# A change to a kernel

A Trainium2 kernel in Tile. Each change is traced through the code before it is run; then its result is given, and at the end why.

## The inputs

From the reference program:

~~~python
D_MODEL = 1024
BATCH = 1
SEQ = 512
DEPTH = 2
HEAD_DIM = 64
ATTN_Q_HEADS = D_MODEL // (2 * HEAD_DIM)
ATTN_KV_HEADS = max(1, ATTN_Q_HEADS // 4)
RET_HEADS = D_MODEL // (2 * HEAD_DIM)
ATTN_WIDTH = ATTN_Q_HEADS * HEAD_DIM
KV_WIDTH = ATTN_KV_HEADS * HEAD_DIM
RET_WIDTH = RET_HEADS * HEAD_DIM
MIX_WIDTH = ATTN_WIDTH + RET_WIDTH
IN_SPLITS = (ATTN_WIDTH,
             ATTN_WIDTH + KV_WIDTH,
             ATTN_WIDTH + 2 * KV_WIDTH,
             ATTN_WIDTH + 2 * KV_WIDTH + RET_WIDTH,
             ATTN_WIDTH + 2 * KV_WIDTH + 2 * RET_WIDTH,
             ATTN_WIDTH + 2 * KV_WIDTH + 3 * RET_WIDTH)
IN_WIDTH = ATTN_WIDTH + 2 * KV_WIDTH + 4 * RET_WIDTH
WINDOW = 128
ATTN_BLOCK = 128
RET_CHUNK = 128
ROPE_THETA = 10000.0
RET_THETA = 10000.0
D_FF = ((8 * D_MODEL // 3 + 127) // 128) * 128
LN_EPS = 1e-5
GN_EPS = 1e-6
DEEPNORM_ALPHA = (2 * DEPTH) ** 0.25
DEEPNORM_BETA = (8 * DEPTH) ** -0.25
_drawn_inputs = setup_inputs
def setup_inputs(seed: int = 0) -> dict:
    key = jax.random.key(seed)
    ks = jax.random.split(key, 16)
    f32 = jnp.float32
    x = jax.random.normal(ks[0], (BATCH, SEQ, D_MODEL), f32)
    col_scale = jnp.concatenate([
        jnp.ones((ATTN_WIDTH + KV_WIDTH,), f32),
        jnp.full((KV_WIDTH,), DEEPNORM_BETA, f32),
        jnp.ones((2 * RET_WIDTH,), f32),
        jnp.full((RET_WIDTH,), DEEPNORM_BETA, f32),
        jnp.ones((RET_WIDTH,), f32)])
    w_in = jax.random.normal(ks[1], (DEPTH, D_MODEL, IN_WIDTH), f32) * (D_MODEL ** -0.5) * col_scale
    w_out = jax.random.normal(ks[2], (DEPTH, MIX_WIDTH, D_MODEL), f32) * (MIX_WIDTH ** -0.5) * DEEPNORM_BETA
    attn_sinks = 0.5 * jax.random.normal(ks[3], (DEPTH, ATTN_Q_HEADS), f32)
    ffn1_w_gu = jax.random.normal(ks[4], (DEPTH, D_MODEL, 2 * D_FF), f32) * (D_MODEL ** -0.5) * DEEPNORM_BETA
    ffn1_w_down = jax.random.normal(ks[5], (DEPTH, D_FF, D_MODEL), f32) * (D_FF ** -0.5) * DEEPNORM_BETA
    ffn2_w_gu = jax.random.normal(ks[6], (DEPTH, D_MODEL, 2 * D_FF), f32) * (D_MODEL ** -0.5) * DEEPNORM_BETA
    ffn2_w_down = jax.random.normal(ks[7], (DEPTH, D_FF, D_MODEL), f32) * (D_FF ** -0.5) * DEEPNORM_BETA
    ln1_g = 1.0 + 0.02 * jax.random.normal(ks[8], (DEPTH, D_MODEL), f32)
    ln1_b = 0.02 * jax.random.normal(ks[9], (DEPTH, D_MODEL), f32)
    ln2_g = 1.0 + 0.02 * jax.random.normal(ks[10], (DEPTH, D_MODEL), f32)
    ln2_b = 0.02 * jax.random.normal(ks[11], (DEPTH, D_MODEL), f32)
    ln3_g = 1.0 + 0.02 * jax.random.normal(ks[12], (DEPTH, D_MODEL), f32)
    ln3_b = 0.02 * jax.random.normal(ks[13], (DEPTH, D_MODEL), f32)
    return {"x": x, "w_in": w_in, "w_out": w_out, "attn_sinks": attn_sinks,
            "ffn1_w_gu": ffn1_w_gu, "ffn1_w_down": ffn1_w_down,
            "ffn2_w_gu": ffn2_w_gu, "ffn2_w_down": ffn2_w_down,
            "ln1_g": ln1_g, "ln1_b": ln1_b, "ln2_g": ln2_g, "ln2_b": ln2_b,
            "ln3_g": ln3_g, "ln3_b": ln3_b}
def setup_inputs(seed=0):
    import zlib
    import numpy as np
    out = dict(_drawn_inputs(seed))
    spreads = {}
    factors = {}
    for name, (base, spread) in spreads.items():
        noise = np.random.default_rng([zlib.crc32(name.encode()), seed]).standard_normal(out[name].shape)
        drawn = base * np.exp(spread * noise) if base else spread * noise
        out[name] = __import__('jax').numpy.asarray(drawn.astype(out[name].dtype))
    for name, factor in factors.items():
        out[name] = (out[name] * factor).astype(out[name].dtype)
    return out
~~~

## The kernel

This version passes the check below.

~~~python
import math
from contextlib import ExitStack
import concourse.bass as bass
from concourse import mybir
from concourse.masks import make_identity
F32 = mybir.dt.float32
F32R = mybir.dt.float32r
AF = mybir.ActivationFunctionType
ALU = mybir.AluOpType
AX = mybir.AxisListType
PSUM = bass.MemoryType.PSUM
DEPTH = 2
SEQ = 512
D = 1024
DFF = 2816
P = 128
KC = D // P
NFP = DFF // 256
NF = DFF // P
NT = SEQ // P
HD = 64
ALPHA = (2 * DEPTH) ** 0.25
LN_EPS = 1e-5
GN_EPS = 1e-6
SCALE = HD ** -0.5
TAIL = 4
SEVEN = (2, 3, 4, 5, 6, 7, 8, 9, 10)
UBUFS = 6
LOOK = 6
DELAY = (4, 3, 9, 9)
QA, KA, VA, QR, KR, VR, GR = 0, 512, 640, 768, 1280, 1792, 2304
NOSYNC = mybir.DependencyInfo(mybir.DependencyClass.NoSync, mybir.DependencyReason.DATA)
class Weights:
    def __init__(self, T, items):
        self.T, self.items = T, items
        self.emitted = self.taken = self.out = 0
        self.ready = []
        self.raws, self.nraw = {}, 0
    def pump(self):
        while self.emitted < len(self.items) and self.emitted < self.taken + LOOK:
            raw, load, pool, cut = self.items[self.emitted]
            if pool is None and self.out >= UBUFS:
                return
            self.load(raw, load)
            if pool is None:
                self.out += 1
                hi, lo = self.T.units()
            else:
                hi, lo = pool()
            self.ready.append(cut(self.raws[raw], hi, lo))
            self.emitted += 1
            for r2, l2, _, _ in self.items[self.emitted :]:
                if r2 != raw:
                    self.load(r2, l2)
                    break
    def load(self, raw, fn):
        if raw not in self.raws:
            self.raws[raw] = fn()
    def take(self):
        self.out += 1
        return self.T.units()
    def get(self):
        self.pump()
        self.taken += 1
        return self.ready.pop(0)
    def done(self, n=1):
        self.out -= n
        self.pump()
class Trunk:
    def __init__(self, tc, ctx):
        self.tc, self.nc = tc, tc.nc
        self.n = 0
        self.now = 0
        self.tasks = []
        nc = self.nc
        self.base = ctx.enter_context(tc.tile_pool(name="base", bufs=1))
        self.rawp = ctx.enter_context(tc.tile_pool(name="rawp", bufs=2))
        self.unit = ctx.enter_context(tc.tile_pool(name="unit", bufs=UBUFS))
        self.small = ctx.enter_context(tc.tile_pool(name="small", bufs=4))
        self.psum = ctx.enter_context(tc.tile_pool(name="psum", bufs=8, space=PSUM))
        self.ident = self.base.tile([P, P], F32, name="ident")
        make_identity(nc, self.ident)
        self.mhalf = self.base.tile([P, 8], F32, name="mhalf")
        nc.vector.memset(self.mhalf, -0.5)
        self.xh = self.base.tile([P, KC, SEQ], F32R, name="xh")
        self.xl = self.base.tile([P, KC, SEQ], F32R, name="xl")
        self.Y = self.base.tile([P, NT, D], F32, name="Y")
    def spawn(self, gen, delay=0):
        task = [self.now + delay, gen]
        self.tasks.append(task)
        return task
    def run(self, task):
        w = next(task[1], None)
        if w is None:
            self.tasks.remove(task)
            return False
        task[0] = self.now + w
        return True
    def step(self):
        self.now += 1
        for task in list(self.tasks):
            while task in self.tasks and task[0] <= self.now:
                self.run(task)
    def finish(self, tasks):
        for task in tasks:
            while task in self.tasks:
                self.run(task)
    def nm(self, s):
        self.n += 1
        return f"{s}_{self.n}"
    def ps(self):
        return self.psum.tile([P, 512], F32, tag="ps", name=self.nm("ps"))
    def raw(self):
        return self.rawp.tile([P, 2048], F32, tag="raw", name=self.nm("raw"))
    def units(self, pool=None, tag="u", bufs=None):
        pool = pool or self.unit
        kw = {} if bufs is None else {"bufs": bufs}
        hi = pool.tile([P, 1024], F32R, tag=tag + "h", name=self.nm("uh"), **kw)
        lo = pool.tile([P, 1024], F32R, tag=tag + "l", name=self.nm("ul"), **kw)
        return hi, lo
    def split(self, hi, lo, src):
        self.nc.scalar.copy(hi, src)
        self.nc.vector.tensor_sub(lo, src, hi.bitcast(F32))
    def mm3(self, out, a, b, start, stop):
        (ah, al), (bh, bl) = a, b
        mm = self.nc.tensor.matmul
        mm(out, ah, bh, start=start, stop=False)
        mm(out, ah, bl, start=False, stop=False)
        mm(out, al, bh, start=False, stop=stop)
    def chain(self, ins, prev):
        if prev is not None:
            self.tc.add_manual_dep(ins.ins, prev.ins.name, NOSYNC, reason="bank order")
        return ins
    def cols_item(self, w, c0, key):
        def load():
            v = self.raw().rearrange("p (k c) -> p k c", k=KC)
            self.nc.sync.dma_start(v, w[:, c0 : c0 + 256].rearrange("(k p) c -> p k c", p=P))
            return v
        def cut(c):
            def go(v, hi, lo):
                hv, lv = (t.rearrange("p (k c) -> p k c", k=KC) for t in (hi, lo))
                self.split(hv, lv, v[:, :, c * P : (c + 1) * P])
                return hv, lv
            return go
        return [(key, load, None, cut(c)) for c in range(2)]
    def pair_item(self, w, c0, key):
        load = self.cols_item(w, c0, key)[0][1]
        def cut(c):
            def go(v, hi, lo):
                r = v[:, :, c * P : (c + 1) * P].rearrange("p k (h i e) -> p k h i e", h=2, e=2)
                h5, l5 = (t.rearrange("p (k h e i) -> p k h e i", k=KC, h=2, e=2) for t in (hi, lo))
                for e in range(2):
                    self.split(h5[:, :, :, e, :], l5[:, :, :, e, :], r[:, :, :, :, e])
                return [t.rearrange("p (k c) -> p k c", k=KC) for t in (hi, lo)]
            return go
        return [(key, load, None, cut(c)) for c in range(2)]
    def heads_item(self, w, cp, key):
        def load():
            v = self.raw().rearrange("p (k v e) -> p k v e", k=KC, v=2)
            for kv in range(2):
                c0 = QA + kv * 256 + cp * P
                self.nc.sync.dma_start(v[:, :, kv, :], w[:, c0 : c0 + P].rearrange("(k p) c -> p k c", p=P))
            return v
        def cut(c):
            def go(v, hi, lo):
                h4, l4 = (t.rearrange("p (k v e) -> p k v e", k=KC, v=2) for t in (hi, lo))
                self.split(h4, l4, v[:, :, :, c * HD : (c + 1) * HD])
                return [t.rearrange("p (k c) -> p k c", k=KC) for t in (hi, lo)]
            return go
        return [(key, load, None, cut(c)) for c in range(2)]
    def wide_item(self, w, c0, kh, key):
        def load():
            v = self.raw().rearrange("p (k c) -> p k c", k=4)
            self.nc.sync.dma_start(v, w[kh * 512 : (kh + 1) * 512, c0 : c0 + 512].rearrange("(k p) c -> p k c", p=P))
            return v
        def cut(j):
            def go(v, hi, lo):
                hv, lv = (t.rearrange("p (k c) -> p k c", k=2) for t in (hi, lo))
                self.split(hv, lv, v[:, 2 * j : 2 * j + 2, :])
                return hv, lv
            return go
        return [(key, load, None, cut(j)) for j in range(2)]
    def rows_item(self, w, r0, key, pools, heads=False):
        def load():
            v = self.raw().rearrange("p (c n) -> p c n", c=2)
            if heads:
                for kv in range(2):
                    q0 = kv * 256 + r0 // 2
                    self.nc.sync.dma_start(v[kv * HD : (kv + 1) * HD],
                                           w[q0 : q0 + P, :].rearrange("(c p) n -> p c n", p=HD))
            else:
                self.nc.sync.dma_start(v, w[r0 : r0 + 256, :].rearrange("(c p) n -> p c n", p=P))
            return v
        def cut(c):
            def go(v, hi, lo):
                self.split(hi, lo, v[:, c, :])
                return hi, lo
            return go
        return [(key, load, pools[c], cut(c)) for c in range(2)]
    def seven_items(self, a, u):
        sums = {}
        def blocks(v):
            h = KC // 2
            return v[:, :h, :P], v[:, h:, :P], v[:, :h, P:], v[:, h:, P:]
        def wide(t):
            return t.rearrange("p (k c) -> p k c", k=KC)
        def first(v, hi, lo):
            hv, lv = wide(hi), wide(lo)
            self.split(hv, lv, v[:, :, :P])
            return hv, lv
        def s12(q):
            def go(v, hi, lo):
                s = sums[q] = self.gpool.tile([P, 4, KC // 2, P], F32, tag="S", name=self.nm("S"), bufs=2)
                a11, a12, a21, a22 = blocks(v)
                self.nc.vector.tensor_add(s[:, 0], a21, a22)
                self.nc.vector.tensor_sub(s[:, 1], s[:, 0], a11)
                hv, lv = wide(hi), wide(lo)
                self.split(hv, lv, s[:, 0:2].rearrange("p s k c -> p (s k) c"))
                return hv, lv
            return go
        def s34(q):
            def go(v, hi, lo):
                s = sums[q]
                a11, a12, a21, a22 = blocks(v)
                self.nc.vector.tensor_sub(s[:, 2], a11, a21)
                self.nc.vector.tensor_sub(s[:, 3], a12, s[:, 1])
                hv, lv = wide(hi), wide(lo)
                self.split(hv, lv, s[:, 2:4].rearrange("p s k c -> p (s k) c"))
                return hv, lv
            return go
        def last(v, hi, lo):
            hv, lv = wide(hi), wide(lo)
            for i, r in enumerate((self.W.raws[a[0][0]], v)):
                ks = slice(i * (KC // 2), (i + 1) * (KC // 2))
                self.split(hv[:, ks], lv[:, ks], blocks(r)[3])
            return hv, lv
        (ka, la, _, _), (ku, lu, _, _) = a[0], u[0]
        return [(ka, la, None, first), (ka, la, None, s12(0)), (ka, la, None, s34(0)), (ku, lu, None, last),
                (ku, lu, None, first), (ku, lu, None, s12(1)), (ku, lu, None, s34(1))]
    def ffn_items(self, gu, down, key):
        items = []
        for fp in range(NFP):
            a = self.cols_item(gu, fp * 256, (key, "a", fp))
            u = self.cols_item(gu, DFF + fp * 256, (key, "u", fp))
            items += self.seven_items(a, u) if fp in SEVEN else a + u
        for fp in range(NFP):
            late = [self.tail_units if fp * 2 + c >= NF - TAIL else None for c in range(2)]
            items += self.rows_item(down, fp * 256, (key, "d", fp), late)
        return items
    def mix_items(self, w_in, w_out, key):
        items = self.cols_item(w_in, KA, (key, "kv"))
        for cp in range(2):
            items += self.heads_item(w_in, cp, (key, "q", cp))
        for kh in range(2):
            items += self.wide_item(w_in, VR, kh, (key, "vr", kh))
        for pp in range(2):
            k = self.pair_item(w_in, KR + pp * 256, (key, "kr", pp))
            q = self.pair_item(w_in, QR + pp * 256, (key, "qr", pp))
            items += k + q
        for kh in range(2):
            items += self.wide_item(w_in, GR, kh, (key, "gr", kh))
        for j in range(4):
            items += self.rows_item(w_out, j * 256, (key, "o", j), [self.out_units if j < 2 else None] * 2, j < 2)
        return items
    def proj(self, out, u, t0, t1):
        hv, lv = u
        for k in range(KC):
            self.mm3(out, (hv[:, k, :], lv[:, k, :]),
                     (self.xh[:, k, t0:t1], self.xl[:, k, t0:t1]), k == 0, k == KC - 1)
            if k == KC - 1 or (k == KC // 2 - 1 and t1 - t0 == SEQ):
                yield
    def projs(self, *args):
        for _ in self.proj(*args):
            self.step()
    def proj_tok(self, out, us, t):
        ts = slice(t * P, (t + 1) * P)
        for k in range(KC):
            hv, lv = us[k // 2]
            self.mm3(out, (self.xh[:, k, ts], self.xl[:, k, ts]), (hv[:, k % 2, :], lv[:, k % 2, :]),
                     k == 0, k == KC - 1)
            if k % 4 == 3:
                self.step()
    def to_xT(self, src, t, c0, dst=None):
        nc = self.nc
        xh, xl = dst or (self.xh, self.xl)
        b = self.ps()
        for c in range(4):
            nc.tensor.transpose(b[:, c * P : (c + 1) * P], src[:, c * P : (c + 1) * P], self.ident)
        bv = b.rearrange("p (c t) -> p c t", c=4)
        ts = slice(t * P, (t + 1) * P)
        self.split(xh[:, c0 : c0 + 4, ts], xl[:, c0 : c0 + 4, ts], bv)
    def y_to_xT(self, t):
        self.to_xT(self.Y[:, t, :512], t, 0)
        self.to_xT(self.Y[:, t, 512:], t, 4)
        yield 0
    def load_ln(self, pool, g, b, tag="ln"):
        gb = pool.tile([P, 2, D], F32, tag=tag, name=self.nm("ln"))
        self.nc.sync.dma_start(gb[:, 0, :], g.partition_broadcast(P))
        self.nc.sync.dma_start(gb[:, 1, :], b.partition_broadcast(P))
        return gb[:, 0, :], gb[:, 1, :]
    def norm(self, t, halves, gb, out=None, delay=4):
        nc = self.nc
        g, b = gb
        y = self.Y[:, t, :]
        st = self.small.tile([P, 2, 6], F32, tag="st", name=self.nm("st"))
        for h in range(2):
            hs = slice(h * 512, (h + 1) * 512)
            nc.vector.scalar_tensor_tensor(out=y[:, hs], in0=y[:, hs], scalar=ALPHA, in1=halves[h],
                                           op0=ALU.mult, op1=ALU.add)
            nc.vector.bn_stats(out=st[:, h, :], in_=y[:, hs])
        mv = self.small.tile([P, 2], F32, tag="mv", name=self.nm("mv"))
        nc.vector.bn_aggr(out=mv, in_=st)
        ve = self.small.tile([P, 1], F32, tag="ve", name=self.nm("ve"))
        nc.vector.tensor_scalar_add(ve, mv[:, 1:2], LN_EPS)
        rs = self.small.tile([P, 1], F32, tag="rs", name=self.nm("rs"))
        nc.gpsimd.tensor_tensor(out=rs, in0=ve, in1=self.mhalf[:, 0:1], op=ALU.pow)
        nc.vector.scalar_tensor_tensor(out=y, in0=y, scalar=mv[:, 0:1], in1=g, op0=ALU.subtract, op1=ALU.mult)
        parts = [slice(0, D)] if out is None else [slice(0, 512), slice(512, D)]
        for hs in parts:
            nc.vector.scalar_tensor_tensor(out=y[:, hs], in0=y[:, hs], scalar=rs, in1=b[:, hs],
                                           op0=ALU.mult, op1=ALU.add)
            if out is not None:
                nc.sync.dma_start(out[t * P : (t + 1) * P, hs], y[:, hs])
        if out is None:
            self.pend.append(self.spawn(self.y_to_xT(t), delay))
    def tail_units(self):
        return self.units(self.fpool, "tl", TAIL)
    def ffn(self, g, b, out=None):
        nc, tc, W = self.nc, self.tc, self.W
        with ExitStack() as ctx:
            hpool = ctx.enter_context(tc.tile_pool(name=self.nm("ffnh"), bufs=1))
            gctx = ExitStack()
            gp = self.gpool = gctx.enter_context(tc.tile_pool(name=self.nm("ffng"), bufs=1))
            hT = hpool.tile([P, NF, SEQ], F32, name=self.nm("hT"))
            H = KC // 2
            Th = gp.tile([P, 4, H, 256], F32R, name=self.nm("Th"))
            Tl = gp.tile([P, 4, H, 256], F32R, name=self.nm("Tl"))
            def sums_of_x():
                x = hT[:, NF - KC :, :]
                B = [[x[:, i * H : (i + 1) * H, j * 256 : (j + 1) * 256] for j in range(2)] for i in range(2)]
                for i in range(2):
                    ks = slice(i * H, (i + 1) * H)
                    for j in range(2):
                        ts = slice(j * 256, (j + 1) * 256)
                        nc.vector.tensor_add(B[i][j], self.xh[:, ks, ts].bitcast(F32), self.xl[:, ks, ts].bitcast(F32))
                        yield 1
                for i, (dst, p_, q_) in enumerate(((B[0][0], B[0][1], B[0][0]), (B[0][1], B[1][1], B[0][1]),
                                                   (B[1][1], B[1][1], B[0][0]), (B[1][0], B[1][0], B[1][1]))):
                    nc.vector.tensor_sub(dst, p_, q_)
                    self.split(Th[:, i], Tl[:, i], dst)
                    yield 1
            def product(out, u, ui, b):
                for k in range(H):
                    self.mm3(out, (u[0][:, ui * H + k, :], u[1][:, ui * H + k, :]),
                             (b[0][:, k, :], b[1][:, k, :]), k == 0, k == H - 1)
            def xb(i, j):
                return [v[:, i * H : (i + 1) * H, j * 256 : (j + 1) * 256] for v in (self.xh, self.xl)]
            def tb(i):
                return Th[:, i], Tl[:, i]
            T1, T3, T2, T4 = (tb(i) for i in range(4))
            def seven(u0, getu, q, u22):
                w, x, y, z = (self.ps() for _ in range(4))
                lo, hi = slice(0, 256), slice(256, 512)
                C = gp.tile([P, 5, 256], F32, tag="C", name=self.nm("C"), bufs=2)
                p1 = gp.tile([P, 256], F32, tag="p1", name=self.nm("p1"), bufs=2)
                t = gp.tile([P, 512], F32, tag="t2", name=self.nm("t2"), bufs=2)
                two = lambda v: v.rearrange("p (b c) -> p b c", b=2)
                product(w[:, lo], u0, 0, xb(0, 0))
                nc.scalar.copy(p1, w[:, lo])
                product(x[:, hi], u0, 1, xb(1, 0))
                W.done()
                self.step()
                us = getu()
                product(y[:, lo], us, 0, T1)
                product(x[:, lo], us, 1, T2)
                W.done()
                self.step()
                nc.vector.tensor_add(C[:, 0:2], p1[:, None, :].to_broadcast([P, 2, 256]), two(x))
                us = getu()
                product(y[:, hi], us, 0, T3)
                nc.vector.tensor_add(two(t), C[:, 0:1, :].to_broadcast([P, 2, 256]), two(y))
                product(z[:, lo], us, 1, xb(1, 1))
                W.done()
                self.step()
                nc.vector.tensor_add(C[:, 4], t[:, hi], y[:, lo])
                u22 = u22 or getu()
                product(z[:, hi], u22, q, T4)
                self.step()
                nc.vector.tensor_add(C[:, 2:4], two(t), two(z))
                return C[:, 1:5].rearrange("p b c -> p (b c)"), u22
            def glu7(fp):
                a, u22 = seven(W.get(), W.get, 0, None)
                nc.scalar.activation(a, a, AF.Silu)
                u, _ = seven(W.get(), W.get, 1, u22)
                W.done()
                nc.vector.scalar_tensor_tensor(out=hT[:, 2 * fp : 2 * fp + 2, :].rearrange("p f t -> p (f t)"), in0=u,
                                               scalar=0.5, in1=a, op0=ALU.mult, op1=ALU.mult)
            def gate(f, a, u, t0, t1):
                sa = gp.tile([P, 512], F32, tag="t2", name=self.nm("t2"), bufs=2)
                nc.scalar.activation(sa[:, : t1 - t0], a[:, : t1 - t0], AF.Silu)
                nc.vector.scalar_tensor_tensor(out=hT[:, f, t0:t1], in0=u[:, : t1 - t0], scalar=0.5,
                                               in1=sa[:, : t1 - t0], op0=ALU.mult, op1=ALU.mult)
            def glu(au, f, t0, t1):
                a, u = self.ps(), self.ps()
                self.projs(a[:, : t1 - t0], au[0], t0, t1)
                self.projs(u[:, : t1 - t0], au[1], t0, t1)
                gate(f, a, u, t0, t1)
            for fp in range(NFP):
                if fp == 0:
                    us = [W.get() for _ in range(6)]
                    au = [(us[0], us[2]), (us[1], us[3])]
                    self.finish(self.pend[:2])
                    more = []
                    for t0 in (0, 256):
                        for c in range(2):
                            glu(au[c], c, t0, t0 + 256)
                            if t0:
                                W.done(2)
                        self.finish(self.pend[2:])
                        if not t0:
                            xs = self.spawn(sums_of_x(), 1)
                        self.pend = []
                        more.append(self.ps())
                        self.projs(more[-1][:, :256], us[4], t0, t0 + 256)
                    W.done()
                    continue
                if fp == 1:
                    a1, u0 = us[5], W.get()
                    for i in range(2):
                        t0 = i * 256
                        u = self.ps()
                        self.projs(u[:, :256], u0, t0, t0 + 256)
                        gate(2, more[i], u, t0, t0 + 256)
                    W.done()
                    u1 = W.get()
                    glu((a1, u1), 3, 0, SEQ)
                    W.done(2)
                    continue
                if fp == NFP - 1:
                    early = W.take()
                    hv = [v.rearrange("p (f t) -> p f t", f=2) for v in early]
                    self.split(hv[0], hv[1], hT[:, 0:2, :])
                if fp in SEVEN:
                    self.finish([xs])
                    glu7(fp)
                    continue
                a0, a1, u0 = W.get(), W.get(), W.get()
                glu((a0, u0), fp * 2, 0, SEQ)
                W.done(2)
                u1 = W.get()
                glu((a1, u1), fp * 2 + 1, 0, SEQ)
                W.done(2)
            gctx.close()
            pool = self.fpool = ctx.enter_context(tc.tile_pool(name=self.nm("ffnd"), bufs=1))
            acc = [[self.ps() for _ in range(2)] for _ in range(NT)]
            def halves():
                for f in range(2):
                    yield hv[0][:, f, :], hv[1][:, f, :]
                for f in range(2, NF):
                    hh = pool.tile([P, 512], F32R, tag="hh", name=self.nm("hh"), bufs=TAIL)
                    hl = pool.tile([P, 512], F32R, tag="hl", name=self.nm("hl"), bufs=TAIL)
                    self.split(hh, hl, hT[:, f, :])
                    yield hh, hl
            def down(f, u, h, t, q):
                ts = slice(t * P, (t + 1) * P)
                hs = slice(q * 512, (q + 1) * 512)
                self.mm3(acc[t][q], (h[0][:, ts], h[1][:, ts]), (u[0][:, hs], u[1][:, hs]), f == 0, f == NF - 1)
            split = halves()
            ahead = [next(split), next(split)]
            for f in range(NF - TAIL):
                if f == NF // 3:
                    gb = self.load_ln(pool, g, b)
                u, h = W.get(), ahead.pop(0)
                ahead.append(next(split))
                for t in range(NT):
                    for q in range(2):
                        down(f, u, h, t, q)
                    if t % 2:
                        self.step()
                W.done(2 if f == 1 else 1)
            ahead += list(split)
            us = [W.get() for _ in range(TAIL)]
            self.pend = []
            for t in range(NT):
                for q in range(2):
                    for i in range(TAIL):
                        down(NF - TAIL + i, us[i], ahead[i], t, q)
                    self.step()
                self.norm(t, acc[t], gb, out, DELAY[t])
    def big(self, shape, dt=F32):
        return self.mpool.tile(shape, dt, tag="t4k", name=self.nm("b"), bufs=8)
    def out_units(self):
        return self.big([P, 1024], F32R), self.big([P, 1024], F32R)
    def tmp(self, tag, bufs, dt=F32):
        return self.cpool.tile([P, 512], dt, tag=tag, name=self.nm(tag), bufs=bufs)
    def mixer(self, sinks, cst, g, b):
        nc, tc, W = self.nc, self.tc, self.W
        with ExitStack() as ctx:
            cp = self.cpool = ctx.enter_context(tc.tile_pool(name=self.nm("mixc"), bufs=1))
            pool = self.mpool = ctx.enter_context(tc.tile_pool(name=self.nm("mix"), bufs=1))
            self.c = {}
            c = self.c
            def const(name, tag=None):
                ap = cst[name]
                c[name] = cp.tile(list(ap.shape), F32, tag=tag or name, name=self.nm(name))
                nc.sync.dma_start(c[name], ap)
            const("ropeC", "cos")
            const("ropeS", "sin")
            for name in ("band", "causal", "diag", "rsc"):
                const(name)
            sk = c["sk"] = cp.tile([P, 8], F32, name=self.nm("sk"))
            nc.sync.dma_start(sk, sinks.partition_broadcast(P))
            c["nsk"] = cp.tile([P, 8], F32, name=self.nm("nsk"))
            nc.vector.tensor_scalar_mul(c["nsk"], sk, -1.0)
            self.kT = [self.tmp("qk", 6, F32R) for _ in range(2)]
            vaT = self.tmp("rr", 7)
            va = self.va = [cp.tile([P, 2, NT, P], F32R, name=self.nm("va")) for _ in range(2)]
            self.qT = [[self.big([P, 2, SEQ], F32R) for _ in range(2)] for _ in range(2)]
            for v in va:
                for kv in range(2):
                    nc.gpsimd.memset(v[:, kv, :, (1 - kv) * HD : (2 - kv) * HD].bitcast(F32), 0.0)
            self.O = pool.tile([P, NT, 512], F32, name=self.nm("O"))
            yah = pool.tile([P, 4, SEQ], F32R, name=self.nm("yah"))
            yal = pool.tile([P, 4, SEQ], F32R, name=self.nm("yal"))
            self.ya = (yah, yal)
            vr = self.vr = pool.tile([P, NT, 512], F32, tag="vr", name=self.nm("vr"))
            def emit_T(kind, u, t0, t1):
                n = t1 - t0
                b_ = self.ps()
                self.projs(b_[:, :n], u, t0, t1)
                C, S = c["ropeC"][:, t0:t1], c["ropeS"][:, t0:t1]
                if kind == "v":
                    nc.scalar.copy(vaT[:, t0:t1], b_[:, :n])
                    return
                r_ = self.tmp("rr", 7)
                self.rotate(r_[:, :n], b_, C, S, n)
                if kind == "k":
                    hi, lo = (x[:, t0:t1] for x in self.kT)
                else:
                    hi, lo = (x[:, kind % 2, t0:t1] for x in self.qT[kind // 2])
                self.split(hi, lo, r_[:, :n])
            first = [(kind, W.get()) for kind in ("k", "v", 0, 1, 2)]
            self.finish(self.pend[:2])
            for kind, u in first:
                if kind in (1, 2):
                    self.finish([self.pend[1 + kind]])
                emit_T(kind, u, 0, 256)
            self.pend = []
            for kind, u in first:
                emit_T(kind, u, 256, SEQ)
                W.done()
            emit_T(3, W.get(), 0, SEQ)
            W.done()
            const("retC", "cos")
            const("retS", "sin")
            b_ = self.ps()
            for n in range(NT):
                nc.tensor.transpose(b_[:, n * P : (n + 1) * P], vaT[:, n * P : (n + 1) * P], self.ident)
            for kv in range(2):
                cs = slice(kv * HD, (kv + 1) * HD)
                self.split(va[0][:, kv, :, cs], va[1][:, kv, :, cs], b_.rearrange("p (n c) -> p n c", n=NT)[:, :, cs])
            att, ret = [], []
            us = [W.get() for _ in range(4)]
            for t in range(NT):
                acc = self.ps()
                self.proj_tok(acc, us, t)
                if t == 0:
                    for n in range(NT):
                        rec = {}
                        for kv in range(2):
                            att.append(self.spawn(self.attention(n, kv, rec), 2 * (2 * n + kv)))
                nc.scalar.copy(vr[:, t, :], acc)
            W.done(4)
            for pp in range(2):
                kq = [[None, None], [None, None]]
                for i in range(2):
                    for cc in range(2):
                        b_ = self.ps()
                        self.projs(b_, W.get(), 0, SEQ)
                        W.done()
                        dst = self.tmp("qk", 6)
                        self.rotate(dst, b_, c["retC"], c["retS"], SEQ)
                        kq[cc][i] = dst
                        if i:
                            ret.append(self.spawn(self.retention(pp * 2 + cc, kq[cc][1], kq[cc][0]), 2))
            us = [W.get() for _ in range(4)]
            gates = []
            for t in range(NT):
                acc = self.ps()
                self.proj_tok(acc, us, t)
                sg = self.tmp("rr", 7)
                nc.scalar.activation(sg, acc, AF.Silu)
                gates.append(sg)
                if t == 2:
                    self.finish(att)
                    self.finish(ret)
                    gb = self.load_ln(pool, g, b, "vr")
            W.done(4)
            def gated(t):
                nc.vector.tensor_mul(gates[t], gates[t], self.O[:, t, :])
                yield 0
                self.to_xT(gates[t], t, 0)
            gd = [self.spawn(gated(0), 0)]
            self.finish(gd)
            gd = [None] + [self.spawn(gated(t), 4 * (t - 1) + 1) for t in range(1, NT)]
            wo = [W.get() for _ in range(8)]
            self.pend = []
            for t in range(NT):
                acc = [self.ps() for _ in range(2)]
                ts = slice(t * P, (t + 1) * P)
                for j in range(8):
                    if j == 4 and t:
                        self.finish([gd[t]])
                    yh, yl = self.ya if j < 4 else (self.xh, self.xl)
                    cc = j % 4
                    for h in range(2):
                        hs = slice(h * 512, (h + 1) * 512)
                        self.mm3(acc[h], (yh[:, cc, ts], yl[:, cc, ts]), (wo[j][0][:, hs], wo[j][1][:, hs]),
                                 j == 0, j == 7)
                    if j % 2:
                        self.step()
                self.norm(t, acc, gb)
            W.done(4)
    def rotate(self, dst, src, C, S, n):
        nc = self.nc
        sw = self.tmp("sw", 2)
        for q in range(4):
            o = q ^ 1
            nc.scalar.copy(sw[q * 32 : q * 32 + 32, :n], src[o * 32 : o * 32 + 32, :n])
        nc.vector.tensor_mul(dst, src[:, :n], C)
        nc.gpsimd.tensor_mul(sw[:, :n], sw[:, :n], S)
        nc.vector.tensor_add(dst, dst, sw[:, :n])
    def attention(self, n, kv, rec):
        nc = self.nc
        c = self.c
        k0 = max(n - 1, 0) * P
        nk = (n + 1) * P - k0
        nb = nk // P
        ns = slice(n * P, (n + 1) * P)
        pr = slice(kv * HD, (kv + 1) * HD)
        hs = slice(kv * 4, kv * 4 + 4)
        den = self.small.tile([P, 4], F32, tag="den", name=self.nm("den"))
        s = self.big([P, 4, 2 * P])
        for c2 in range(2):
            sb = self.ps().rearrange("p (c k) -> p c k", c=2)
            q, k = self.qT[c2], self.kT
            for cc in range(2):
                self.mm3(sb[:, cc, :nk], (q[0][pr, cc, ns], q[1][pr, cc, ns]),
                         (k[0][pr, k0 : k0 + nk], k[1][pr, k0 : k0 + nk]), True, True)
            nc.vector.tensor_tensor(out=s[:, c2 * 2 : c2 * 2 + 2, :nk], in0=sb[:, :, :nk],
                                    in1=c["band"][:, None, 2 * P - nk :].to_broadcast([P, 2, nk]), op=ALU.min)
        m = self.small.tile([P, 4], F32, tag="m", name=self.nm("m"))
        nc.vector.tensor_reduce(out=m, in_=s[:, :, :nk], op=ALU.max, axis=AX.X)
        nc.vector.scalar_tensor_tensor(out=m, in0=m, scalar=-SCALE, in1=c["nsk"][:, hs], op0=ALU.mult, op1=ALU.min)
        es = self.small.tile([P, 4], F32, tag="es", name=self.nm("es"))
        nc.vector.tensor_add(es, m, c["sk"][:, hs])
        for cc in range(4):
            nc.scalar.activation(s[:, cc, :nk], s[:, cc, :nk], AF.Exp, bias=m[:, cc : cc + 1], scale=SCALE,
                                 accum_out=den[:, cc : cc + 1])
        nc.scalar.activation(es, es, AF.Exp)
        nc.vector.tensor_add(den, den, es)
        nc.vector.reciprocal(den, den)
        for cc in range(4):
            nc.scalar.activation(s[:, cc, :nk], s[:, cc, :nk], AF.Copy, scale=den[:, cc : cc + 1])
        yield 3
        pT = [self.big([P, 2, 512], F32R) for _ in range(2)]
        for kb in range(nb):
            tb = self.ps()
            for cc in range(4):
                nc.tensor.transpose(tb[:, cc * P : (cc + 1) * P], s[:, cc, kb * P : (kb + 1) * P], self.ident)
            self.split(pT[0][:, kb, :], pT[1][:, kb, :], tb)
        yield 1
        if kv == 0:
            rec["yb"] = self.ps()
        yb = rec["yb"]
        for kb in range(nb):
            blk = n - nb + 1 + kb
            self.mm3(yb, (self.va[0][:, kv, blk, :], self.va[1][:, kv, blk, :]), (pT[0][:, kb, :], pT[1][:, kb, :]),
                     kv == 0 and kb == 0, kv == 1 and kb == nb - 1)
        if kv == 1:
            self.split(self.ya[0][:, :, ns], self.ya[1][:, :, ns], yb.rearrange("p (c q) -> p c q", c=4))
    def retention(self, p, qT, kT):
        nc = self.nc
        c, vr, O = self.c, self.vr, self.O
        cj, wk, wq, g128 = (c["rsc"][:, i, :] for i in range(4))
        hp = slice(2 * p, 2 * p + 2)
        ST = []
        for h in range(2):
            pr = slice(h * HD, (h + 1) * HD)
            sb = self.ps()
            for n in range(NT):
                ns = slice(n * P, (n + 1) * P)
                nc.tensor.matmul(sb[:, ns], kT[pr, ns], qT[pr, ns], start=True, stop=True)
            st = self.tmp("rr", 7).rearrange("p (n i) -> p n i", n=NT)
            nc.vector.scalar_tensor_tensor(out=st, in0=sb.rearrange("p (n i) -> p n i", n=NT),
                                           scalar=cj[:, 2 * p + h : 2 * p + h + 1],
                                           in1=c["causal"][:, None, :].to_broadcast([P, NT, P]),
                                           op0=ALU.mult, op1=ALU.mult)
            ST.append(st)
        kb = self.ps()
        for n in range(NT - 1):
            ns = slice(n * P, (n + 1) * P)
            nc.tensor.transpose(kb[:, ns], kT[:, ns], self.ident)
        N3 = (NT - 1) * P
        kw = self.tmp("rr", 7)[:, :N3]
        nc.vector.tensor_tensor(out=kw.rearrange("p (n h e) -> p n h e", n=NT - 1, h=2),
                                in0=kb[:, :N3].rearrange("p (n h e) -> p n h e", n=NT - 1, h=2),
                                in1=wk[:, None, hp, None].to_broadcast([P, NT - 1, 2, HD]), op=ALU.mult)
        yield 1
        kvb = self.ps()
        for n in range(NT - 1):
            ns = slice(n * P, (n + 1) * P)
            nc.tensor.matmul(kvb[:, ns], kw[:, ns], vr[:, n, p * P : (p + 1) * P], start=True, stop=True)
        st = self.tmp("rr", 7)[:, :N3].rearrange("p (n e) -> p n e", n=NT - 1)
        nc.vector.tensor_tensor(out=st, in0=kvb[:, :N3].rearrange("p (n e) -> p n e", n=NT - 1),
                                in1=c["diag"][:, None, :].to_broadcast([P, NT - 1, P]), op=ALU.mult)
        for n in range(1, NT - 1):
            nc.vector.scalar_tensor_tensor(out=st[:, n, :], in0=st[:, n - 1, :], scalar=g128[:, p : p + 1],
                                           in1=st[:, n, :], op0=ALU.mult, op1=ALU.add)
        yield 1
        ob = self.ps()
        prev = None
        for n in range(NT):
            ns = slice(n * P, (n + 1) * P)
            if n:
                ins = nc.tensor.matmul(ob[:, ns], qT[:, ns], st[:, n - 1, :], start=True, stop=False)
                prev = self.chain(ins, prev)
            for h in range(2):
                o0 = n * P + h * HD
                ins = nc.tensor.matmul(ob[:, o0 : o0 + HD], ST[h][:, n, :],
                                       vr[:, n, p * P + h * HD : p * P + (h + 1) * HD],
                                       start=n == 0, stop=n == 0 or h == 1)
                prev = self.chain(ins, prev)
        G = 2 * NT
        oc = self.tmp("rr", 7).rearrange("p (n h e) -> p n h e", n=NT, h=2)
        nc.vector.tensor_tensor(out=oc, in0=ob.rearrange("p (n h e) -> p n h e", n=NT, h=2),
                                in1=wq[:, None, hp, None].to_broadcast([P, NT, 2, HD]), op=ALU.mult)
        ocg = oc.rearrange("p n h e -> p (n h) e")
        mu = self.small.tile([P, G], F32, tag="gmu", name=self.nm("gmu"))
        nc.vector.tensor_reduce(out=mu, in_=ocg, op=ALU.add, axis=AX.X)
        nc.vector.tensor_scalar_mul(mu, mu, 1.0 / HD)
        nc.vector.tensor_tensor(out=ocg, in0=ocg, in1=mu[:, :, None].to_broadcast([P, G, HD]), op=ALU.subtract)
        sq = self.tmp("rr", 7).rearrange("p (g e) -> p g e", g=G)
        nc.scalar.activation(sq, ocg, AF.Square)
        yield 1
        var = self.small.tile([P, G], F32, tag="gvar", name=self.nm("gvar"))
        nc.vector.tensor_reduce(out=var, in_=sq, op=ALU.add, axis=AX.X)
        nc.vector.tensor_scalar(out=var, in0=var, scalar1=1.0 / HD, scalar2=GN_EPS, op0=ALU.mult, op1=ALU.add)
        nc.gpsimd.tensor_tensor(out=var, in0=var, in1=self.mhalf[:, :G], op=ALU.pow)
        nc.vector.tensor_tensor(out=O[:, :, p * P : (p + 1) * P].rearrange("p n (h e) -> p n h e", h=2), in0=oc,
                                in1=var.rearrange("p (n h) -> p n h", n=NT)[:, :, :, None].to_broadcast([P, NT, 2, HD]),
                                op=ALU.mult)
def build(tc, x, w_in, w_out, sinks, f1gu, f1d, f2gu, f2d, l1g, l1b, l2g, l2b, l3g, l3b, cst, out):
    with ExitStack() as ctx:
        T = Trunk(tc, ctx)
        nc = tc.nc
        def load_x(t):
            nc.sync.dma_start(T.Y[:, t, :], x[0, t * P : (t + 1) * P, :])
        load_x(0)
        load_x(1)
        T.pend = [T.spawn(T.y_to_xT(t), DELAY[3]) for t in range(NT)]
        T.finish(T.pend[:2])
        items = []
        for l in range(DEPTH):
            items += T.ffn_items(f1gu[l], f1d[l], (l, 0))
            items += T.mix_items(w_in[l], w_out[l], (l, 1))
            items += T.ffn_items(f2gu[l], f2d[l], (l, 2))
        T.W = Weights(T, items)
        for i in (0, 2):
            T.W.load(items[i][0], items[i][1])
        load_x(2)
        load_x(3)
        for l in range(DEPTH):
            T.ffn(l1g[l], l1b[l])
            T.mixer(sinks[l], cst, l2g[l], l2b[l])
            T.ffn(l3g[l], l3b[l], out[0] if l == DEPTH - 1 else None)
def tables():
    import numpy as np
    f = np.float32
    pos = np.arange(SEQ, dtype=f)
    rope_f = f(10000.0) ** (-np.arange(0, HD, 2, dtype=f) / f(HD))
    ret_f = f(1.0) / (f(10000.0) ** np.linspace(0.0, 1.0, HD // 2, dtype=f))
    t = {}
    for nm, fr in (("rope", rope_f), ("ret", ret_f)):
        ang = (pos[:, None] * fr[None, :]).astype(f)
        c, s = np.cos(ang).T, np.sin(ang).T
        t[nm + "C"] = np.concatenate([c, c, c, c], 0)
        t[nm + "S"] = np.concatenate([-s, s, -s, s], 0)
    i, j = np.arange(P)[:, None], np.arange(P)[None, :]
    big = np.finfo(f).max
    t["band"] = np.concatenate([np.where(j > i, big, -big), np.where(j <= i, big, -big)], 1)
    t["causal"] = (j >= i).astype(f)
    t["diag"] = ((i // HD) == (j // HD)).astype(f)
    lg = np.log1p(-np.exp2(-5.0 - np.arange(8, dtype=np.float64)))
    a = np.arange(P, dtype=np.float64)[:, None]
    r = np.zeros((P, 4, 8))
    r[:, 0] = np.exp(-(a + 1.0) * lg) * SCALE
    r[:, 1] = np.exp((P - 1.0 - a) * lg) * SCALE
    r[:, 2] = np.exp((a + 1.0) * lg)
    g = np.exp(P * lg)
    for p in range(4):
        r[:HD, 3, p], r[HD:, 3, p] = g[2 * p], g[2 * p + 1]
    t["rsc"] = r
    return {n: np.ascontiguousarray(v, dtype=f) for n, v in t.items()}
_INS = ['x', 'w_in', 'w_out', 'attn_sinks', 'ffn1_w_gu', 'ffn1_w_down', 'ffn2_w_gu', 'ffn2_w_down',
        'ln1_g', 'ln1_b', 'ln2_g', 'ln2_b', 'ln3_g', 'ln3_b']
_OUTS = [((1, SEQ, D), 'float32')]
def kernel(**inputs):
    import numpy as _np
    import concourse.bacc as _bacc
    import concourse.tile as _tile
    from concourse import mybir as _mybir
    from concourse.bass_utils import run_bass_kernel_spmd as _run
    nc = _bacc.Bacc("TRN2", target_bir_lowering=False, num_devices=1, dynamic_dma_scratch_size=1024)
    arrays, args, cst = {}, [], {}
    for name in _INS:
        a = _np.ascontiguousarray(inputs[name])
        arrays[f"in_{name}_dram"] = a
        args.append(nc.dram_tensor(f"in_{name}_dram", a.shape, _mybir.dt.from_np(a.dtype), kind="ExternalInput").ap())
    for name, a in tables().items():
        arrays[f"c_{name}_dram"] = a
        cst[name] = nc.dram_tensor(f"c_{name}_dram", a.shape, _mybir.dt.from_np(a.dtype), kind="ExternalInput").ap()
    out = nc.dram_tensor("out_0_dram", _OUTS[0][0], F32, kind="ExternalOutput").ap()
    with _tile.TileContext(nc) as tc:
        build(tc, *args, cst, out)
    r = _run(nc, [arrays], core_ids=[0])
    return r.results[0]["out_0_dram"]
~~~

## The check

Each version is built for the chip and then run in the instruction-level simulator with its race detector on. The run must end, and the outputs must be finite and agree with the reference within bounds. A version can fail by a data race, a semaphore race, a deadlock, NaN or inf, wrong values, a read of memory that it has not written, or a refusal by the build. The simulator fills memory that was never written with NaN and refuses most reads of bytes that still belong to an earlier tile. Tile gives a tile its slot at its first write; tiles of one tag take their slots in the order in which the code first writes them, while other ready work may be reordered; a deadlock over slots is found when the kernel is built. The race detector takes semaphore waits and drains, with what follows from them, as order. Queue order serves between TensorE's matmuls and transposes, except in the row-tile case below; on another engine it does not order a compute instruction's write after an earlier compute instruction's read, whatever the distance. It also counts as data races, when nothing orders them, two engines on one PSUM bank and 32-partition quadrant, reads included; two matmuls from different row tiles of one tiling mode into one bank and quadrant; and two Pool instructions in which different Q7 cores both read or both write the same 16 partitions, the cores being counted from each operand's start partition. A wait on an engine's compute instruction covers its earlier compute instructions. Most reads of SBUF or PSUM bytes last written under another tensor's name are refused, padding included.

## Change 1, to the kernel above

~~~diff
--- before.py
+++ after.py
@@ -71,7 +71,9 @@
         self.tc, self.nc = tc, tc.nc
         self.n = 0
         self.now = 0
+        self.pin = True
         self.tasks = []
+        self.later = []
         nc = self.nc
         self.base = ctx.enter_context(tc.tile_pool(name="base", bufs=1))
         self.rawp = ctx.enter_context(tc.tile_pool(name="rawp", bufs=2))
@@ -119,8 +121,11 @@
         lo = pool.tile([P, 1024], F32R, tag=tag + "l", name=self.nm("ul"), **kw)
         return hi, lo
     def split(self, hi, lo, src):
-        self.nc.scalar.copy(hi, src)
-        self.nc.vector.tensor_sub(lo, src, hi.bitcast(F32))
+        a = self.nc.scalar.copy(hi, src)
+        b = self.nc.vector.tensor_sub(lo, src, hi.bitcast(F32))
+        if self.pin:
+            self.tc.keep_in_program_order(a)
+            self.tc.keep_in_program_order(b)
     def mm3(self, out, a, b, start, stop):
         (ah, al), (bh, bl) = a, b
         mm = self.nc.tensor.matmul
@@ -134,7 +139,12 @@
     def cols_item(self, w, c0, key):
         def load():
             v = self.raw().rearrange("p (k c) -> p k c", k=KC)
-            self.nc.sync.dma_start(v, w[:, c0 : c0 + 256].rearrange("(k p) c -> p k c", p=P))
+            src = w[:, c0 : c0 + 256].rearrange("(k p) c -> p k c", p=P)
+            if self.later is not None:
+                self.later.append(lambda: self.nc.sync.dma_start(v[:, :, P:], src[:, :, P:]))
+                self.nc.sync.dma_start(v[:, :, :P], src[:, :, :P])
+            else:
+                self.nc.sync.dma_start(v, src)
             return v
         def cut(c):
             def go(v, hi, lo):
@@ -242,7 +252,10 @@
         for fp in range(NFP):
             a = self.cols_item(gu, fp * 256, (key, "a", fp))
             u = self.cols_item(gu, DFF + fp * 256, (key, "u", fp))
-            items += self.seven_items(a, u) if fp in SEVEN else a + u
+            if fp == 0:
+                items += [a[0], u[0], a[1], u[1]]
+            else:
+                items += self.seven_items(a, u) if fp in SEVEN else a + u
         for fp in range(NFP):
             late = [self.tail_units if fp * 2 + c >= NF - TAIL else None for c in range(2)]
             items += self.rows_item(down, fp * 256, (key, "d", fp), late)
@@ -408,7 +421,8 @@
             for fp in range(NFP):
                 if fp == 0:
                     us = [W.get() for _ in range(6)]
-                    au = [(us[0], us[2]), (us[1], us[3])]
+                    self.pin = False
+                    au = [us[0:2], us[2:4]]
                     self.finish(self.pend[:2])
                     more = []
                     for t0 in (0, 256):
@@ -766,8 +780,11 @@
             items += T.mix_items(w_in[l], w_out[l], (l, 1))
             items += T.ffn_items(f2gu[l], f2d[l], (l, 2))
         T.W = Weights(T, items)
-        for i in (0, 2):
+        for i in (0, 1):
             T.W.load(items[i][0], items[i][1])
+        for fn in T.later:
+            fn()
+        T.later = None
         load_x(2)
         load_x(3)
         for l in range(DEPTH):
~~~

### Trace

1. The hunks, in order.
 - `Trunk.__init__`: adds the flag `self.pin = True` and the list `self.later = []`; no memory.
 - `split`: keeps the results of `scalar.copy` and `vector.tensor_sub` as `a` and `b`, and passes both to `tc.keep_in_program_order` while `pin` is true.
 - `cols_item.load`: while `later` is a list, one DMA of a [128, 8, 256] raw tile becomes two of [128, 8, 128], the second queued as a lambda.
 - `ffn_items`: for fp 0 the item order becomes a0, u0, a1, u1 (tag `uh`/`ul`, 6 slots; tag `raw`, 2 slots).
 - `ffn`: clears `pin` after six gets, and re-pairs `au`.
 - `build`: preloads items 0 and 1, runs the deferred lambdas, sets `later` to None.

2. Are the right raws preloaded? Under the old order items were a0, a1, u0, u1, so indices 0 and 2 named raws a and u. Now items[0] has key `((0,0),"a",0)` and items[1] has `((0,0),"u",0)`. Indices 0 and 1 therefore name the same two raws, and both loads run once, guarded by `if raw not in self.raws`.

3. Does every byte of these raws get written before it is read? `load` for a writes `v[:, :, :P]` and appends a lambda for `v[:, :, P:]`; the same happens for u. `v` and `src` are locals of each call, so the lambdas do not share a late-bound variable. `for fn in T.later: fn()` runs both before `T.later = None`, and before any cut is traced, because the first `pump` happens in `W.get()` inside `T.ffn`. cut(0) reads columns 0..127 and cut(1) reads 128..255, each half with a writer traced earlier. Tile tracks dependencies by access and generates the semaphores, so each copy waits on the DMA of its half. The halves are disjoint, so the lack of order between DMAs does no harm.

4. Do other loads enter the deferring branch? `cols_item.load` is called by `W.load` only. Before `T.later = None` only the two preloads run; `y_to_xT` and `load_x` do not touch it. Later calls, including those through `pair_item`, see None and issue one whole DMA. `None` is tested with `is not None`, so the empty list at the start also defers. No half is left behind.

5. DMA legality. Source [128 rows, 8, 128] and destination [128 partitions, 8 with step 256, 128] both have unit last step and runs of 512 bytes; dim 0 of the SBUF side is one partition row. Nothing is out of bounds.

6. Raw slots under alternation: can a third raw be written before a first one's second cut is traced? There are two slots. By hand in the first FFN:
 - emit item 0 (a): the scan finds u, already loaded, and breaks.
 - emit item 1 (u): the next item with another key is item 2 (a), already in `raws`; `load` does nothing and it breaks.
 - emit item 2 (a): the scan finds item 3 (u), loaded.
 - emit item 3 (u): the scan finds fp 1's a, which is loaded third and takes a's slot.
 - emit item 4 (fp 1's a): the scan finds fp 1's u, loaded fourth, which takes u's slot.
 At the third load both cuts of a are traced, at the fourth both cuts of u. The release depends on these readers, so nothing stale is read and no wait points backwards.

7. The same place in a later FFN. After the first cut of the mixer's last row item (o, 3) the scan loads a into o2's slot, whose two cuts are done. Then the second cut of o3; the scan now finds a, loaded. Emitting a0 loads u into o3's slot, which has both cuts behind it. If `pump` stops between a0 and u1 for lack of units, only a and u are live, so no third raw is asked for. No cycle of slots appears.

8. Do the gets return what `au` assumes? `ready` is popped in item order: us = a0, u0, a1, u1, then fp 1's a0 and a1. `us[0:2]` is [a0, u0] and `us[2:4]` is [a1, u1]. `glu` uses `au[0]` as gate and `au[1]` as up. `us[4]` still feeds `more`, and `us[5]` becomes `a1` with fp 1's first up unit following. The wiring holds.

9. Unit slots: six units are out after the six gets. In pass t0=0 no `done`. In t0=256, c=0 ends with `W.done(2)`, which lets two more units be traced; they take the slots of us[0] and us[1], a0 and u0, whose last reads are just traced. c=1 frees us[2] and us[3], a1 and u1, also fully read. The old order freed a slot of a1 that still had readers to come; the new one is tidier. Counts of `done` are unchanged: 4, then 1 for us[4].

10. Pinning: which instructions are held? Splits from `T.finish(T.pend[:2])` (x tiles 0 and 1) and the splits of the six first items; `pin` becomes False right after and never returns. On ACT: four x copies, then a0, u0, a1, u1, fp 1 a0, fp 1 a1; on DVE the matching subtracts. Could an earlier pinned one need a later one? The x copies need transposes and x DMAs; a1 needs the deferred DMA, already on the sync queue; fp 1's a copy needs a DMA that waits on pinned cuts of a, earlier in the list. Every need points back in program order. `load_x(2)` and `load_x(3)` are queued before fp 1's load, so that wait does not block them. No hold closes a loop.

11. Is the call itself accepted? `keep_in_program_order` is handed the returned object, while `add_manual_dep` is given `ins.ins`. Its definition is not printed, and the Trainium skill does not say. An added ordering restriction removes no data dependency, so no race can come of it if it does what its name says; this stays the one open point.

12. PSUM and values: no bank, shape or engine changes. Every product has the same operands as before and the summation order over k is untouched. No tile grows, so space is as in the passing version.

13. Weighing: no fault was found on the printed lines. The riskiest new access is the a1 cut's read of `v[:, :, P:]`, written by a deferred DMA; `for fn in T.later: fn()` before any `W.get()` closes it. Next is the alternating raw order, closed by the scan in `pump` that finds a raw already in `raws`. What remains is the unprinted helper, a possible build refusal. The forecast is a pass.

Verdict before the run: it passes the check (chance of passing: 90 in 100).

### Result

The version passed the check.

## Why change 1 passed

A near version read memory that it had not written, or went out of bounds:

~~~text
RuntimeError: Attempt to read data for sbuf tensor raw_18_139 (id: 22) accessed memory that's potentially conflicting with
  - raw_5_110 (line 116, 
~~~

From that version to this one:

~~~diff
--- before.py
+++ after.py
@@ -141,5 +141,5 @@
             v = self.raw().rearrange("p (k c) -> p k c", k=KC)
             src = w[:, c0 : c0 + 256].rearrange("(k p) c -> p k c", p=P)
-            if self.pin:
+            if self.later is not None:
                 self.later.append(lambda: self.nc.sync.dma_start(v[:, :, P:], src[:, :, P:]))
                 self.nc.sync.dma_start(v[:, :, :P], src[:, :, :P])
@@ -253,5 +253,8 @@
             a = self.cols_item(gu, fp * 256, (key, "a", fp))
             u = self.cols_item(gu, DFF + fp * 256, (key, "u", fp))
-            items += self.seven_items(a, u) if fp in SEVEN else a + u
+            if fp == 0:
+                items += [a[0], u[0], a[1], u[1]]
+            else:
+                items += self.seven_items(a, u) if fp in SEVEN else a + u
         for fp in range(NFP):
             late = [self.tail_units if fp * 2 + c >= NF - TAIL else None for c in range(2)]
@@ -420,5 +423,5 @@
                     us = [W.get() for _ in range(6)]
                     self.pin = False
-                    au = [(us[0], us[2]), (us[1], us[3])]
+                    au = [us[0:2], us[2:4]]
                     self.finish(self.pend[:2])
                     more = []
@@ -778,8 +781,9 @@
             items += T.ffn_items(f2gu[l], f2d[l], (l, 2))
         T.W = Weights(T, items)
-        for i in (0, 2):
+        for i in (0, 1):
             T.W.load(items[i][0], items[i][1])
         for fn in T.later:
             fn()
+        T.later = None
         load_x(2)
         load_x(3)
~~~

The riskiest place is the second half of each split load: `v[:, :, P:]` has a writer only if the lambda put in `self.later` is called. `for fn in T.later: fn()` runs once, so no load may defer after it. `T.later = None` right behind it, with `if self.later is not None:` in `load`, ensures this: the two preloads defer, every later call of `cols_item.load` issues one whole DMA.

The near version tested `if self.pin:` instead. `pin` stays True until after `us = [W.get() for _ in range(6)]`, and the first `pump` loads fp 1's raws inside those gets. They appended lambdas that nothing called any more, so their right halves were never written.

The name fits: four `ps` tiles take 1 to 4, the preloads are raw_5 and raw_6, five names in `ffn` take 7 to 11, three unit pairs 12 to 17, so raw_18 is fp 1's `a`. With two raw slots it reuses the bytes of raw_5, fp 0's `a`. The read is likely the cut of its columns from 128 up, the only unwritten half.

The deciding rule, most reads of bytes last written under another tensor's name are refused, comes from the check and the message.

On a chip. No chip run of this version is shown, and a pass in the simulator leaves that open.

The trace in hindsight. The forecast was right, and for the right reason. Steps 3 and 4 decided it: both lambdas run before any cut, and "No half is left behind" follows from `T.later = None`. Step 6 also recounts: fp 1's `a` is the third raw and takes the slot of fp 0's `a`. No step that the forecast rests on is false. Step 9's aside that the old order freed a slot of a1 is not borne out: there too `W.done(2)` came right after the last reads of a0 and u0, the two units it counted, and whether a new unit then took a1's slot depends on how Tile picks among slots, which is not shown. Step 11 left the unprinted `keep_in_program_order` open; the pass shows that the build accepts the call with the returned object, and that the pinned order closes no loop in this build. How that helper works inside stays unseen.

To carry over. When a load is split and one part is put in a list for later, check that the condition for deferring turns false no later than the list is drained, and trace which prefetch loads run in between.
